# A change to a kernel

A Trainium2 kernel in Tile. Each change is traced through the code before it is run; then its result is given, and at the end why.

## The inputs

From the reference program:

~~~python
D_MODEL = 1024
BATCH = 1
SEQ = 256
DEPTH = 2
N_A_LAYERS = DEPTH // 2
N_B_LAYERS = DEPTH - N_A_LAYERS
ALPHA = (2.0 * DEPTH) ** 0.25
BETA = (8.0 * DEPTH) ** -0.25
LN_EPS = 1e-5
ROPE_THETA = 10000.0
NEG = -1e30
RET_HEADS = 4
RET_DK = D_MODEL // RET_HEADS
RET_DV = 2 * RET_DK
RET_CHUNK = 128
NSA_HEADS = 16
NSA_GROUPS = 4
NSA_REP = NSA_HEADS // NSA_GROUPS
NSA_DH = D_MODEL // NSA_HEADS
KV_W = NSA_GROUPS * NSA_DH
CMP_LEN = 32
CMP_STRIDE = 16
CMP_HIDDEN = 256
SLC_BLOCK = 64
SLC_TOPK = 16
WINDOW = 512
Q_BLOCK = 128
FORCE_BONUS = 1e3
N_EXPERTS = 16
N_EXPERT_GROUPS = 4
EXPERTS_PER_GROUP = N_EXPERTS // N_EXPERT_GROUPS
TOP_K = 2
D_EXPERT = 512
kernel_name = 'hybrid_retnet_nsa_moe'
~~~

The reference program's inputs, by name, type and shape:

~~~text
x: float32 [1, 256, 1024]
ret_w_in: float32 [1, 1024, 6144]
ret_w_out: float32 [1, 2048, 1024]
nsa_w_kv: float32 [1024, 1536]
cmp_pe_k: float32 [32, 64]
cmp_pe_v: float32 [32, 64]
cmp_k_w1: float32 [2048, 256]
cmp_k_w2: float32 [256, 64]
cmp_v_w1: float32 [2048, 256]
cmp_v_w2: float32 [256, 64]
nsa_w_in: float32 [1, 1024, 1072]
nsa_w_out: float32 [1, 1024, 1024]
router_w: float32 [1024, 16]
router_b: float32 [16]
moe_w_gate: float32 [2, 16, 1024, 512]
moe_w_up: float32 [2, 16, 1024, 512]
moe_w_down: float32 [2, 16, 512, 1024]
ln_mix_g: float32 [2, 1024]
ln_mix_b: float32 [2, 1024]
ln_ffn_g: float32 [2, 1024]
ln_ffn_b: float32 [2, 1024]
~~~

## The kernel

This version passes the check below. Parts that the changes do not touch are left out, as marked.

~~~python
from contextlib import ExitStack
import numpy as np
import concourse.bass as bass
import concourse.tile as tile
from concourse import mybir
from concourse.bass import ds
F32 = mybir.dt.float32
F32R = mybir.dt.float32r
BF16 = mybir.dt.bfloat16
I32 = mybir.dt.int32
AF = mybir.ActivationFunctionType
ALU = mybir.AluOpType
AX = mybir.AxisListType
PSUM = bass.MemoryType.PSUM
P = 128
ALPHA = float(np.float32(4.0 ** 0.25))
EPS = 1e-5
# ... lines 18 to 24 stand in the diff
N_RET, N_NSA = 32, 18
C_ID, C_TRI, C_IOTA, C_TIE, C_RANK, C_RV, C_N = 0, 128, 256, 320, 336, 352, 353
R_COS, R_SIN, R_DEC, R_N = 0, 256, 512, 512 + 4 * 384
N_CQ, N_SQ, N_CK, N_SK, N_M0, N_M1, N_M2, N_N = 0, 64, 192, 256, 384, 656, 784, 1056
W_RT, W_GT, W_K2, W_V2, W_PK, W_PV, W_LN, W_N = 0, 128, 512, 640, 768, 784, 800, 864
class Weights:
    def __init__(self, tc, ring, stage, srcs, depth, bufs):
        self.nc = tc.nc
        self.stage = stage
        self.srcs, self.bufs = srcs, bufs
        self.free = []
        self.lend(ring, depth, len(srcs))
        self.home = {}
# ... lines 38 to 56 stand in the diff
            self.pending[self.loaded] = {0, 1}
            self.loaded += 1
    def done(self, g):
        self.pending[g // 2].discard(g % 2)
        self.pump()
    def ahead(self, n=99, eng=None):
        while n and self.next < 2 * len(self.srcs) and self.next // 2 < self.loaded:
            g = self.next
            c, half = divmod(g, 2)
            r = self.raw[c][:, half * 1024:(half + 1) * 1024]
            if self.srcs[c][1][half]:
                self.parts[g] = (r, None)
# ... lines 69 to 76 stand in the diff
                self.staged += 1
                self.done(g)
                n -= 1
            self.next += 1
    def drop(self):
        g, plain = self.held.pop(0)
        if plain:
            self.done(g)
        else:
            self.staged -= 1
    def take(self, k):
        self.ahead()
        hi, lo = self.parts.pop(self.used)
        self.held.append((self.used, lo is None))
        self.used += 1
        v = lambda t: t.rearrange("p (k n) -> p k n", k=k)
        return v(hi), None if lo is None else v(lo)
    def get(self, k):
        while self.held:
            self.drop()
        return self.take(k)
def moe_order():
    o = []
    for e in range(NE + 1):
        if e < NE:
            o += [(e, j) for j in range(4)]
        if e > 0:
            o += [(e - 1, 4), (e - 1, 5)]
    return o
class Trunk:
    def __init__(self, ctx, tc, t, dbg=None):
        self.ctx, self.tc, self.nc, self.t = ctx, tc, tc.nc, t
        self.dbg = dbg or {}
        pool = lambda name, bufs, **k: ctx.enter_context(tc.tile_pool(name=name, bufs=bufs, **k))
# ... lines 111 to 120 stand in the diff
    def dump(self, name, ap):
        if name in self.dbg:
            self.nc.sync.dma_start(self.dbg[name], ap)
    def phase(self, name, **k):
        return self.tc.tile_pool(name=name, bufs=1, reuse_waits="tile", **k)
    def sums(self, pool, name):
        return [[pool.tile([P, 512], F32, tag=f"y{tb}{nh}", name=f"{name}_{tb}{nh}") for nh in range(2)] for tb in range(2)]
    def more_chunks(self, side, l):
        self.extra = self.tc.alloc_tile_pool(name=f"extra{l}", bufs=1, side=side, reuse_waits="tile")
        self.W.lend(self.extra, EXTRA, N_RET + 96 if l == 0 else len(self.W.srcs))
        self.W.pump()
    def right(self, name):
        return self.tc.alloc_tile_pool(name=name, bufs=1, side="right", reuse_waits="tile")
    def bank(self):
        self.nrot += 1
        pool = self.more if self.more is not None and self.nrot % 2 else self.rot
        return pool.tile([P, 512], F32, tag="b", name=f"bank{self.nrot}")
    def hilo(self, hi, lo, src):
        self.nc.scalar.copy(hi, src)
        self.nc.vector.tensor_sub(lo, src, hi.bitcast(F32))
    def setup(self, x):
# ... lines 142 to 147 left out
        self.rb = pp.tile([P, NE], F32, name="rb")
        self.W.pump()
        nc.gpsimd.dma_start(wsm, t["w_small"])
        nc.gpsimd.dma_start(self.rb, t["router_b"][None, :].to_broadcast([P, NE]))
        self.ident = cst[:, C_ID:C_ID + P]
# ... lines 153 to 155 left out
        nc.vector.tensor_copy(self.idb, self.ident)
# ... lines 157 to 159 left out
        self.two = pp.tile([P, 64], F32, name="two")
        nc.vector.tensor_add(self.two, self.ident[:, 0:64], self.ident[:, 64:128])
        nc.scalar.mul(self.ai, self.ident, ALPHA)
# ... lines 163 to 165 left out
    def rsqrt(self, pool, v, name):
        nc = self.nc
        n = v.shape[1]
        new = lambda c: pool.tile([P, n], F32, tag=f"rs_{c}{n}", name=f"{name}_{c}", bufs=2)
        a, d, y, q = new("a"), new("d"), new("y"), new("q")
        nc.vector.tensor_scalar_add(a, v, EPS)
        nc.vector.tensor_scalar(d, v, EPS, -0.5, op0=ALU.add, op1=ALU.mult)
        nc.vector.tensor_scalar(q.bitcast(I32), a.bitcast(I32), 1, None, op0=ALU.logical_shift_right)
        nc.vector.tensor_scalar(y.bitcast(I32), q.bitcast(I32), -1, 0x5F3759DF, op0=ALU.mult, op1=ALU.add)
        for _ in range(3):
            if n == 1:
                nc.vector.scalar_tensor_tensor(q, y, y, d, op0=ALU.mult, op1=ALU.mult)
# ... lines 178 to 180 left out
            nc.vector.scalar_tensor_tensor(y, q, 1.5, y, op0=ALU.add, op1=ALU.mult)
        return y
    def stats(self, pool, blocks, name):
        nc = self.nc
        n, m = len(blocks), len(blocks[0])
        st = pool.tile([P, n, m, 6], F32, tag=f"bn{n}{m}", name=f"{name}_st", bufs=2)
        mv = pool.tile([P, n, 2], F32, tag=f"bnmv{n}", name=f"{name}_mv", bufs=2)
        for i, parts in enumerate(blocks):
            for j, p in enumerate(parts):
                nc.vector.bn_stats(st[:, i, j, :], p)
            nc.vector.bn_aggr(mv[:, i, :], st[:, i])
        return mv, self.rsqrt(pool, mv[:, :, 1], name)
    def transpose_rows(self, src, dst):
        for j in range(0, 8, 2):
            b = self.bank()
            for jj in range(2):
                for tb in range(2):
                    self.nc.tensor.transpose(b[:, jj * 256 + tb * P:jj * 256 + tb * P + P],
                                             src[:, tb, (j + jj) * P:(j + jj + 1) * P], self.ident)
            dst(j, b.rearrange("p (a b) -> p a b", a=2))
    def proj_T(self, xh, xl):
        b = self.bank().rearrange("p (a b) -> p a b", a=2)
        for half in range(2):
            wh, wl = self.W.get(4)
            for kk in range(4):
                k = 4 * half + kk
                for m in range(2):
                    c = slice(m * P, m * P + P)
                    for i, (w, x) in enumerate(((wh, xh), (wh, xl), (wl, xh))):
                        self.nc.tensor.matmul(b[:, m, :], w[:, kk, c], x[:, k, :],
                                              start=(k == 0 and i == 0 and m == 0), stop=(k == 7 and i == 2 and m == 1))
        return b
    def proj(self, xh, xl):
        b = [self.bank(), self.bank()]
        for q in range(4):
            wh, wl = self.W.get(2)
            for kk in range(2):
                k = 2 * q + kk
                for tb in range(2):
                    c = slice(tb * P, tb * P + P)
                    for i, (x, w) in enumerate(((xh, wh), (xl, wh), (xh, wl))):
                        self.nc.tensor.matmul(b[tb], x[:, k, c], w[:, kk, :],
# ... lines 223 to 225 left out
        for tb in range(2):
            for nh in range(2):
                self.nc.tensor.matmul(y[tb][nh], self.ai, x[:, tb, nh * 512:nh * 512 + 512], start=True, stop=False)
    def out_step(self, x, w, y, tb, nh, last=False):
        c, n = slice(tb * P, tb * P + P), slice(nh * 512, nh * 512 + 512)
        for i, (a, b) in enumerate(((0, 0), (1, 0), (0, 1))):
            self.nc.tensor.matmul(y[tb][nh], x[a][:, c], w[b][:, 0, n], start=False, stop=last and i == 2)
    def proj_out(self, xh, xl, y):
        w = self.W.get(1)
        for tb in range(2):
            for nh in range(2):
                self.out_step((xh, xl), w, y, tb, nh)
    def out_tail(self, rows, y):
        while self.W.held:
            self.W.drop()
        ws = []
        def step(tb, nh):
            if not ws:
                ws.extend(self.W.take(1) for _ in rows)
            for i, (x, w) in enumerate(zip(rows, ws)):
                self.out_step(x, w, y, tb, nh, i == len(rows) - 1)
                if tb and nh:
                    self.W.drop()
        return step
    def retention(self, y):
# ... lines 251 to 256 left out
        with self.phase("x") as xp:
# ... lines 258 to 260 left out
            self.transpose_rows(x, lambda j, b: self.hilo(xh[:, j:j + 2, :], xl[:, j:j + 2, :], b))
# ... lines 262 to 273 left out
        def out_T(h, o, sg):
            for pr in range(2):
                b = self.bank().rearrange("p (a b) -> p a b", a=2)
                for d in range(2):
                    for tb in range(2):
                        nc.tensor.transpose(b[:, d, tb * P:tb * P + P],
                                            o[:, tb, (2 * pr + d) * P:(2 * pr + d + 1) * P], self.ident)
                gt = keep.tile([P, 2, 256], F32, tag="gt", name=f"gt{h}{pr}", bufs=1)
                nc.vector.tensor_mul(gt, b, sg[pr])
                self.hilo(gh[:, 2 * pr:2 * pr + 2, :], gl[:, 2 * pr:2 * pr + 2, :], gt)
        def gated(pool, h):
            return [pool.tile([P, 4, 256], F32R, tag=f"g{c}", name=f"g{c}{h}") for c in "hl"]
        prev = None
        for h in range(4):
            q = rope(self.proj_T(xh, xl), f"q{h}")
            if prev is not None:
                gh, gl = gated(keep, h - 1)
# ... lines 291 to 298 left out
            for tb in range(2):
                self.hilo(vh[:, tb, :], vl[:, tb, :], vb[tb])
            if h == 1:
                self.router(pool, 0)
            sb = self.bank()
# ... lines 304 to 312 left out
            self.hilo(smh, sml, sm)
            sg = []
            for pr in range(2):
                gbk = self.proj_T(xh, xl)
                s = keep.tile([P, 2, 256], F32, tag="sg", name=f"sg{h}{pr}", bufs=3)
                nc.scalar.activation(s, gbk, AF.Silu)
                sg.append(s)
            o = keep.tile([P, 2, 512], F32, tag="o", name=f"o{h}")
            obs = []
            for tb in range(2):
                ob = self.bank()
# ... lines 324 to 329 left out
                obs.append(ob)
# ... lines 331 to 336 left out
            for tb, ob in enumerate(obs):
                nc.vector.tensor_scalar(o[:, tb, :], ob, mv[:, tb, 0:1], rs[:, tb:tb + 1], op0=ALU.subtract, op1=ALU.mult)
# ... lines 339 to 342 left out
        gh, gl = gated(out, 3)
# ... lines 344 to 347 left out
    def router(self, pool, l):
        nc, pp = self.nc, self.pp
        wr = self.wsm[:, W_RT:W_RT + 128].rearrange("p (k e) -> p k e", k=8)
        g, b = [self.wsm[:, W_LN + 32 * l + o:W_LN + 32 * l + o + 8].unsqueeze(2).to_broadcast([P, 8, NE]) for o in (0, 8)]
        self.wp = pp.tile([P, 8, NE], F32, tag="wp", name=f"wp{l}")
        self.rsum = pp.tile([P, 2, NE], F32, tag="rsum", name=f"rsum{l}")
        wb = pool.tile([P, 8, NE], F32, name=f"wb{l}")
        su = pool.tile([P, 2, NE], F32, name=f"su{l}")
# ... lines 356 to 361 left out
        b = self.bank()
        nc.tensor.matmul(b[:, 0:2 * NE], one, su.rearrange("p a b -> p (a b)"), start=True, stop=True)
        nc.scalar.copy(self.rsum.rearrange("p a b -> p (a b)"), b[:, 0:2 * NE])
    def mix_norm(self, keep, pool, y, tail, hh, hl, l, acc):
# ... lines 366 to 368 left out
        st = pool.tile([P, 2, 2, 6], F32, name=f"mst{l}")
        mv = pool.tile([P, 2, 2], F32, name=f"mmv{l}")
        ex = pool.tile([P, 2, NE], F32, name=f"ex{l}")
# ... lines 372 to 374 left out
        def bn(tb, nh):
            nc.scalar.copy(half(r, tb, nh), y[tb][nh])
            nc.vector.bn_stats(st[:, tb, nh, :], y[tb][nh])
        def turn(tb, nh):
            b = self.bank()
            for k in range(4):
                nc.tensor.transpose(b[:, k * P:k * P + P], half(r, tb, nh)[:, k * P:k * P + P], self.ident)
            nc.scalar.copy(rT[tb][nh], b.rearrange("p (k t) -> p k t", k=4))
        def logits(tb, nh):
            if nh == 0:
                lg[tb] = self.bank()
            for k in range(4 * nh, 4 * nh + 4):
                nc.tensor.matmul(lg[tb][:, 0:NE], rT[tb][nh][:, k - 4 * nh, :], self.wp[:, k, :], start=(k == 0), stop=(k == 7))
        def dev(tb):
            rs[tb] = self.rsqrt(pool, mv[:, tb, 1:2], f"mx{l}{tb}")
        def minus(tb):
            nc.vector.scalar_tensor_tensor(ex[:, tb, :], self.rsum[:, 0], mv[:, tb, 0:1], lg[tb][:, 0:NE],
                                           op0=ALU.mult, op1=ALU.subtract)
            nc.vector.scalar_tensor_tensor(ex[:, tb, :], ex[:, tb, :], rs[tb], self.rsum[:, 1], op0=ALU.mult, op1=ALU.subtract)
        def norm(tb):
            def scale():
                nc.vector.scalar_tensor_tensor(r[tb], r[tb], mv[:, tb, 0:1], self.gb[:, 0, :],
                                               op0=ALU.subtract, op1=ALU.mult)
            def shift():
                nc.vector.scalar_tensor_tensor(h[tb], r[tb], rs[tb], self.gb[:, 1, :], op0=ALU.mult, op1=ALU.add)
            return scale, shift
        def low(tb):
            (nc.gpsimd if POOL and not tb else nc.vector).tensor_sub(hl[tb], h[tb], hh[tb].bitcast(F32))
        def dummy(f):
            nc.scalar.activation(st[0:1, 0, 0, 0:1], self.ident[0:1, 0:1], f)
# ... lines 405 to 409 left out
        nc.vector.bn_aggr(mv[:, 0, :], st[:, 0])
        dev(0)
        tail(1, 0)
        turn(0, 0)
        turn(0, 1)
# ... lines 415 to 422 left out
        self.W.ahead(POOL1, nc.gpsimd)
        nc.scalar.copy(hh[0], h[0])
        turn(1, 0)
        turn(1, 1)
# ... lines 427 to 431 left out
        nc.vector.bn_aggr(mv[:, 1, :], st[:, 1])
        norms[1][0]()
        low(0)
        self.W.ahead(POOL2, nc.gpsimd)
# ... lines 436 to 440 left out
        dummy(AF.Silu)
        norms[1][1]()
        nc.scalar.copy(hh[1], h[1])
        alpha(1)
        oh, rest = self.route(keep, pool, ex, l)
# ... lines 446 to 449 left out
        return y, oh, rest
    def route(self, keep, pool, ex, l):
        nc, cst = self.nc, self.cst
        aff = keep.tile([P, 2, NE], F32, name=f"aff{l}")
# ... lines 454 to 457 left out
        s = pool.tile([P, 2, NE], F32, name=f"s{l}")
        nc.vector.tensor_tensor(s, aff, self.rb[:, None, :].to_broadcast([P, 2, NE]), op=ALU.add)
        tie = cst[:, C_TIE:C_TIE + 16].rearrange("p (i j) -> p i j", i=4)
        def rank(v, n, name):
# ... lines 462 to 464 left out
            nc.vector.scalar_tensor_tensor(a, a, 2.0 ** 64, tie[:, None, :, :].to_broadcast([P, n, 4, 4]),
                                           op0=ALU.mult, op1=ALU.is_gt)
# ... lines 467 to 471 left out
        nc.vector.scalar_tensor_tensor(top, r1, 2.0, s8, op0=ALU.is_lt, op1=ALU.mult)
# ... lines 473 to 477 left out
        ch = keep.tile([P, 2, NE], BF16, name=f"ch{l}")
        nc.vector.scalar_tensor_tensor(ch.rearrange("p t (g i) -> p (t g) i", g=4), r2.unsqueeze(2).to_broadcast([P, 8, 4]), 1.0, sel,
                                       op0=ALU.is_lt, op1=ALU.mult)
        pb = self.bank()
        nc.tensor.matmul(pb[:, 0:NE], self.trib, ch[:, 0, :], start=True, stop=True)
        nc.tensor.matmul(pb[:, NE:2 * NE], self.oneb, ch[:, 0, :], start=True, stop=False)
        nc.tensor.matmul(pb[:, NE:2 * NE], self.trib, ch[:, 1, :], start=False, stop=True)
        pos = self.pos = keep.tile([P, 2, NE], F32, name=f"pos{l}")
        nc.vector.scalar_tensor_tensor(flat(pos), pb[:, 0:2 * NE], 1.0, flat(ch), op0=ALU.add, op1=ALU.mult)
        def weights():
            cb = self.bank()
            nc.tensor.matmul(cb[:, 0:NE], self.oneb, ch[:, 0, :], start=True, stop=False)
            nc.tensor.matmul(cb[:, 0:NE], self.oneb, ch[:, 1, :], start=False, stop=True)
            cnt = keep.tile([P, 1], F32, name=f"cnt{l}")
            nc.vector.tensor_reduce(cnt, cb[:, 0:NE], axis=AX.X, op=ALU.max)
            self.cnt = keep.tile([P, 1], I32, name=f"cnti{l}")
            nc.vector.tensor_copy(self.cnt, cnt)
            w = self.w = keep.tile([P, 2, NE], F32, name=f"w{l}")
            nc.vector.tensor_mul(w, aff, ch)
            ws = keep.tile([P, 2], F32, name=f"ws{l}")
            nc.vector.tensor_reduce(ws, w, axis=AX.X, op=ALU.add)
            nc.vector.reciprocal(ws, ws)
            nc.vector.tensor_tensor(w, w, ws.unsqueeze(2).to_broadcast([P, 2, NE]), op=ALU.mult)
        return self.one_hot(keep, 0, l), weights
    def one_hot(self, pool, g, l):
        o = pool.tile([P, 2, 4, 64], F32R, tag="oh", name=f"oh{l}_{g}", bufs=1)
        for tb in range(2):
# ... lines 505 to 508 left out
    def experts(self, pool, keep, oh0, rest, hh, hl, y, l):
        nc = self.nc
        iota = self.cst[:, C_IOTA:C_IOTA + 64]
        oh, oT, xT, ws = {0: oh0}, {}, {}, {}
        def gather_step(g, j, b, ps):
            for i, (hx, tb) in ps:
                for jj in range(2):
# ... lines 516 to 524 stand in the diff
                return [lambda j=j: gather_step(g, j, bank(), ps) for j in range(0, 8, 2)]
# ... lines 526 to 543 stand in the diff
            for i in range(2):
                for tb in range(2):
                    pair = oh[g][:, tb, 2 * i:2 * i + 2, :].bitcast(F32).rearrange("p e s -> p (e s)")
                    nc.tensor.transpose(b[:, (2 * i + tb) * P:(2 * i + tb + 1) * P], pair, self.ident)
# ... lines 548 to 628 stand in the diff
                                            pe[:, 0, :].unsqueeze(2).to_broadcast([P, 2, 64]), op=ALU.is_equal)
                    b = self.bank()
                    for j in range(8):
                        n = 0
                        for tb in range(2):
                            for hx in (hh, hl):
                                nc.tensor.matmul(b[:, j * 64:j * 64 + 64], hx[tb][:, j * P:j * P + P], o[:, tb],
                                                 start=(n == 0), stop=(n == 3))
                                n += 1
# ... lines 638 to 711 stand in the diff
            hh, hl = [[pool.tile([P, 1024], F32R, name=f"h{c}{l}{tb}") for tb in range(2)] for c in "hl"]
            with self.phase(f"route{l}") as rp:
                y, oh, rest = self.mix_norm(pool, rp, y, self.out_tail(rows, y), hh, hl, l, acc)
            keep.release()
            with self.phase(f"exp{l}") as ep:
                self.experts(ep, pool, oh, rest, hh, hl, y, l)
                if l == 1:
# ... lines 719 to 721 left out
    def norm_rows(self, pool, y, name):
# ... lines 723 to 725 left out
        nc.vector.scalar_tensor_tensor(mr, mv[:, :, 0], -1.0, rs, op0=ALU.mult, op1=ALU.mult)
        n = pool.tile([P, 2, 1024], F32, tag="xT", name=f"{name}_n", bufs=2)
        for nh in range(2):
            c = slice(nh * 512, nh * 512 + 512)
            nc.scalar.activation(n[:, 0, c], y[0][nh], AF.Identity, bias=mr[:, 0:1], scale=rs[:, 0:1])
            nc.vector.tensor_scalar(n[:, 1, c], y[1][nh], mv[:, 1, 0:1], rs[:, 1:2], op0=ALU.subtract, op1=ALU.mult)
# ... lines 732 to 735 left out
    def next_rows(self, pool, y, res, hTh, hTl):
# ... lines 737 to 740 left out
        for j in range(0, 8, 2):
            b = self.bank().rearrange("p (a b) -> p a b", a=2)
            t = pool.tile([P, 2, 256], F32, tag="nt", name=f"nt{j}", bufs=2)
            for jj in range(2):
                for tb in range(2):
                    nc.tensor.transpose(b[:, jj, tb * P:tb * P + P], n[:, tb, (j + jj) * P:(j + jj + 1) * P], self.ident)
                nc.scalar.activation(t[:, jj], b[:, jj], AF.Identity, bias=self.wsm[:, o + 8 + j + jj:o + 9 + j + jj],
                                     scale=self.wsm[:, o + j + jj:o + 1 + j + jj])
            nc.vector.tensor_copy(hTh[:, j:j + 2, :], t)
            nc.vector.tensor_sub(hTl[:, j:j + 2, :], t, hTh[:, j:j + 2, :].bitcast(F32))
        for tb in range(2):
# ... lines 752 to 756 left out
        for tb in range(2):
# ... lines 758 to 761 left out
    def nsa(self, pool, norm, keep_hT):
# ... lines 763 to 771 left out
        def rope(b, q, tb, n, out, pr):
# ... lines 773 to 777 left out
            nc.vector.tensor_tensor(t1[:, 0:n].rearrange("p h a d -> p (h a) d"),
                                    b.rearrange("p h (a d) -> p (h a) d", a=2),
                                    cos[:, None, :].to_broadcast([P, 2 * n, 32]), op=ALU.mult)
            for a in range(2):
                nc.vector.tensor_tensor(t2[:, 0:n, a], bv[:, :, 1 - a],
                                        sin[:, None, a * 32:a * 32 + 32].to_broadcast([P, n, 32]), op=ALU.mult)
# ... lines 784 to 786 left out
        with self.tc.tile_pool(name="more", bufs=4, space=PSUM, reuse_waits="tile") as self.more:
            with self.phase("nkv") as pr:
# ... lines 789 to 794 left out
                for half in range(2):
# ... lines 796 to 802 left out
                    for tb in range(2):
# ... lines 804 to 806 left out
                        self.hilo(qs[:, :, 0, :], qs[:, :, 1, :], q)
                        def turn(half=half, tb=tb, qs=qs):
                            for hh in range(2):
                                b = self.bank()
                                for i in range(4):
                                    nc.tensor.transpose(b[:, i * P:i * P + P],
                                                        qs[:, 4 * hh + i].rearrange("p a b -> p (a b)").bitcast(F32), self.ident)
                                (nc.scalar.copy if hh else nc.vector.tensor_copy)(
                                    QT[half][:, 4 * hh:4 * hh + 4, tb * P:tb * P + P],
                                    b.rearrange("p (h t) -> p h t", h=4))
                        turns.append(turn)
# ... lines 818 to 827 left out
    def shared_kv(self, pool, pr, rope, hTh, hTl, KH, KL, VS, gates):
# ... lines 829 to 834 left out
        for tb in range(2):
# ... lines 836 to 839 left out
            nc.scalar.copy(kv2[1][:, tb], bv[:, 1].unsqueeze(2).to_broadcast([P, 4, 2, 64]))
        def turn_cmp():
            for a in range(2):
                for gp in range(2):
                    b = self.bank()
                    for gg in range(2):
                        for tb in range(2):
                            nc.tensor.transpose(b[:, gg * 256 + tb * P:gg * 256 + tb * P + P],
                                                flat(kv2[a][:, tb, 2 * gp + gg]), self.ident)
                    bv = b.rearrange("p (g t) -> p g t", g=2)
                    nc.vector.tensor_copy(KC[0:64, a, 2 * gp:2 * gp + 2, :], bv[0:64])
                    nc.scalar.copy(KC[64:128, a, 2 * gp:2 * gp + 2, 0:255], bv[64:128, :, 1:256])
        def keys(br, bs):
            turns = []
            for tb in range(2):
# ... lines 855 to 860 left out
                self.hilo(kh, kl, kb)
                nc.scalar.copy(VS[:, br, tb], bv[:, 1])
                def turn(tb=tb, kh=kh, kl=kl):
                    col = ((128, 0), (272, 400))[br][tb]
                    for src, dst, eng in ((kh, KH, nc.scalar.copy), (kl, KL, nc.vector.tensor_copy)):
                        b = self.bank()
                        for g in range(4):
                            nc.tensor.transpose(b[:, g * P:g * P + P], flat(src[:, g]).bitcast(F32), self.ident)
                        eng(dst[:, :, col:col + P], b.rearrange("p (g t) -> p g t", g=4))
                turns.append(turn)
            return turns
        def blocks(a):
# ... lines 873 to 882 left out
            self.hilo(bst[:, :, 0, 0:60], bst[:, :, 1, 0:60], bf)
            return bst
        def hidden(a, bst):
            b = self.bank()
            for q in range(4):
                wh, wl = self.W.get(4)
                for kk in range(4):
                    j = 4 * q + kk
                    nc.tensor.matmul(b[:, 0:256], flat(bst[:, j]), wh[:, kk, :], start=(j == 0), stop=False)
                    nc.tensor.matmul(b[:, 0:256], flat(bst[:, j]), wl[:, kk, :], start=False, stop=(j == 15))
            c = pr.tile([64, 256], F32, tag="cf", name=f"cf{a}", bufs=2)
            nc.scalar.copy(c, b[64:128, 0:256])
            nc.vector.tensor_add(c, b[0:64, 0:256], c)
            return c
# ... lines 897 to 905 left out
        ck = hidden(0, bst)
# ... lines 907 to 912 left out
        self.hilo(wgh, wgl, wg.rearrange("p (k n) -> p k n", k=8))
        gb = self.bank()
# ... lines 915 to 918 left out
        nc.scalar.activation(ge, gb[0:48, 0:256], AF.Exp, scale=-1.0)
        cv = hidden(1, bst)
        def small(VC):
            b = self.bank()
            for tb in range(2):
                nc.tensor.transpose(b[:, tb * 48:tb * 48 + 48], ge[:, tb * P:tb * P + P], self.ident[0:48, 0:48])
# ... lines 925 to 928 left out
            b = self.bank()
            for a, c in enumerate((ck, cv)):
                nc.scalar.activation(c, c, AF.Gelu_apprx_tanh)
                for m in range(2):
                    nc.tensor.transpose(b[:, a * 128 + m * 64:a * 128 + m * 64 + 64], c[:, m * P:m * P + P], self.ident[0:64, 0:64])
# ... lines 934 to 940 left out
            b = self.bank()
# ... lines 942 to 946 left out
            for o in (0, 64):
                nc.scalar.copy(KH[o:o + 64, :, 256:271], bv)
            for o in (0, 64):
                nc.vector.tensor_sub(KL[o:o + 64, :, 256:271], bv, KH[0:64, :, 256:271].bitcast(F32))
            b = self.bank()
            for m in range(2):
                nc.tensor.matmul(b[:, 0:64], hv[:, m].rearrange("p g n -> p (g n)"), w2[1][:, m, :], start=(m == 0), stop=(m == 1))
            for g in range(4):
                nc.scalar.copy(VC[:, g, :], b[32 * g:32 * g + 16, 0:64])
        return small
    def attention(self, ap, rot2, QT, KH, KL, VS, VC, gates, mk, oTh, oTl):
        nc = self.nc
        class Unit:
# ... lines 960 to 975 left out
            def scores(u, r):
                lhs = QT[u.g // 2][:, 4 * (u.g % 2) + r, u.qb * P:u.qb * P + P]
                runs = [(0, 0, 256, 272, 128), (256, 256, 272, 400, 272)] if u.qb else [(0, 128, 272, 0, 272)]
                for off, kc, kn, mc, ml in runs:
                    b = self.bank()
# ... lines 981 to 983 left out
                    for k, (lo, hi) in u.cols.items():
                        if off <= lo < off + kn:
                            u.s[r, k] = v = b[:, lo - off:hi - off]
                            nc.vector.tensor_reduce(u.mn[:, r, k:k + 1], v, axis=AX.X, op=ALU.min)
            def exps(u, r):
                for k, (lo, hi) in u.cols.items():
                    nc.scalar.activation(u.pt[:, r, lo:hi], u.s.pop((r, k)), AF.Exp, bias=u.mn[:, r, k:k + 1],
                                         scale=-1.0, accum_out=u.sm[:, r, k:k + 1])
            def weigh(u):
# ... lines 993 to 995 left out
                if u.qb == 0:
                    nc.vector.tensor_scalar(u.cf[:, :, 0], u.cf[:, :, 0], self.cst[:, C_RV:C_RV + 1], None, op0=ALU.mult)
            def scale(u, r):
                for k, (lo, hi) in u.cols.items():
                    nc.vector.tensor_scalar(u.pt[:, r, lo:hi], u.pt[:, r, lo:hi], u.cf[:, r, k:k + 1], None, op0=ALU.mult)
            def turn(u, t):
                c, v = u.tiles[t]
                kn = v.shape[0]
                b = rot2.tile([P, 512], F32, tag="t", name=f"tb{u.i}_{t}")
                for r in range(4):
                    slot = (r % 2) * 2 + r // 2
                    nc.tensor.transpose(b[0:kn, slot * P:slot * P + P], u.pt[:, r, c:c + kn], self.ident)
                u.pT[t] = ap.tile([P, 512], F32, tag="pT", name=f"pT{u.i}_{t}", bufs=3)
                (nc.vector.tensor_copy if t == 0 else nc.scalar.copy)(u.pT[t][0:kn], b[0:kn])
            def values(u, t):
# ... lines 1011 to 1017 left out
                if t == len(u.tiles) - 1:
                    o = u.ob[:, 0:256].rearrange("p (a t) -> p a t", a=2)
                    qc = slice(u.qb * P, u.qb * P + P)
                    self.hilo(oTh[:, 2 * u.g:2 * u.g + 2, qc], oTl[:, 2 * u.g:2 * u.g + 2, qc], o)
        us = {}
        for t in range(-2, 8):
# ... lines 1024 to 1027 left out
            if t >= 0:
                u = us[t]
                n = len(u.tiles)
                a = [lambda t=t, u=u: u.turn(t) for t in range(n)]
                b = [lambda t=t, u=u: u.values(t) for t in range(n)]
                back = a[:2] + [x for p in zip(b, a[2:]) for x in p] + b[-2:]
            for r in range(4):
# ... lines 1035 to 1042 left out
                if 0 <= t + 1 < 8:
                    us[t + 1].scale(r)
# ... lines 1045 to 1048 left out
    def run(self):
# ... lines 1050 to 1057 left out
        hTh, hTl = [keep.tile([P, 8, 256], F32R, name=f"hT{c}") for c in "hl"]
# ... lines 1059 to 1078 left out
def _tables():
# ... lines 1080 to 1085 left out
    cst[:, C_TIE:C_TIE + 16] = np.where(np.arange(4)[None, :] < np.arange(4)[:, None], -2.0 ** -90, 0).reshape(-1)
# ... lines 1087 to 1102 left out
    for tb in range(2):
        ct, st = c[tb * P:tb * P + P], s[tb * P:tb * P + P]
        nsa[:, N_CK + 32 * tb:N_CK + 32 * tb + 32] = ct
        nsa[:, N_SK + 64 * tb:N_SK + 64 * tb + 64] = np.concatenate([-st, st], 1)
# ... lines 1107 to 1114 left out
def _layout(v):
    rows = lambda w: np.ascontiguousarray(w.reshape(-1, P, w.shape[1]).transpose(1, 0, 2)).reshape(P, -1)
# ... lines 1117 to 1130 left out
        d += wide(wkv[:, 512 * i:512 * i + 512])
    for w in (v["cmp_k_w1"], v["cmp_v_w1"]):
        d += [rows(w[:1024]), rows(w[1024:])]
    for i in range(2):
        d += wide(nin[:, 512 * i:512 * i + 512])
    for i in range(4):
        d += [rows(nout[256 * i:256 * i + 256])]
# ... lines 1138 to 1145 stand in the diff
                           + [v[f"ln_{n}_{c}"][l].reshape(8, P).T for l in range(2) for n in ("mix", "ffn") for c in "gb"], 1)
    ln = np.stack([np.stack([v[f"ln_{k}_g"][l], v[f"ln_{k}_b"][l]]) for l in range(2) for k in ("mix", "ffn")])
    return {"x": v["x"], "w_dense": np.stack(d), "w_moe": wm, "w_small": small, "router_b": v["router_b"], "ln_rows": ln}
def kernel(**inputs):
    import concourse.bacc as bacc
    from concourse.bass_utils import run_bass_kernel_spmd
    ins = _layout({k: np.asarray(a) for k, a in inputs.items()})
    ins.update(_tables())
# ... lines 1154 to 1164 left out
~~~

## The check

Each version is built for the chip and then run in the instruction-level simulator with its race detector on. The run must end, and the outputs must be finite and agree with the reference within bounds. A version can fail by a data race, a semaphore race, a deadlock, NaN or inf, wrong values, a read of memory that it has not written, or a refusal by the build. The simulator fills memory that was never written with NaN and refuses most reads of bytes that still belong to an earlier tile. Tile gives a tile its slot at its first write; tiles of one tag take their slots in the order in which the code first writes them, while other ready work may be reordered; a deadlock over slots is found when the kernel is built.

## Change 1, to the kernel above

~~~diff
--- before.py
+++ after.py
@@ -18,7 +18,6 @@
 NEG = 1e30
 NE = 16
 DEPTH, EXTRA, BUFS, TAIL = 7, 5, 4, 4
-PLAIN = ((3, 5), (3, 5))
 POOL = 1
 POOL1, POOL2 = 2, 2
 NCMP = 15
@@ -38,19 +37,22 @@
         self.loaded = self.freed = self.next = self.used = self.staged = 0
         self.raw, self.parts, self.pending = {}, {}, {}
         self.held = []
-    def lend(self, pool, n, end):
-        self.free += [(pool, n, end)] * n
+    def lend(self, pool, n, end, tag="raw"):
+        self.free += [(pool, n, end, tag)] * n
     def pump(self):
         while self.freed in self.pending and not self.pending[self.freed]:
             del self.pending[self.freed], self.raw[self.freed]
-            self.free.append(self.home.pop(self.freed))
+            place = self.home.pop(self.freed)
+            self.staged -= place[0] is self.stage
+            self.free.append(place)
             self.freed += 1
         while self.loaded < len(self.srcs):
             place = next((f for f in self.free if self.loaded < f[2]), None)
-            if place is None:
+            if place is None or place[0] is self.stage and self.staged == self.bufs:
                 break
             self.free.remove(place)
-            t = place[0].tile([P, 2048], F32, tag="raw", name=f"raw{self.loaded}", bufs=place[1])
+            self.staged += place[0] is self.stage
+            t = place[0].tile([P, 2048], F32, tag=place[3], name=f"raw{self.loaded}", bufs=place[1])
             self.nc.sync.dma_start(t, self.srcs[self.loaded][0])
             self.home[self.loaded] = place
             self.raw[self.loaded] = t
@@ -69,8 +71,8 @@
             elif self.staged == self.bufs:
                 return
             else:
-                hi = self.stage.tile([P, 1024], F32R, tag="whi", name=f"whi{g}")
-                lo = self.stage.tile([P, 1024], F32R, tag="wlo", name=f"wlo{g}")
+                t = self.stage.tile([P, 2, 1024], F32R, tag="st", name=f"st{g}", bufs=self.bufs)
+                hi, lo = t[:, 0], t[:, 1]
                 self.nc.scalar.copy(hi, r)
                 (eng or self.nc.vector).tensor_sub(lo, r, hi.bitcast(F32))
                 self.parts[g] = (hi, lo)
@@ -111,10 +113,10 @@
         self.pp = pool("persist", 1)
         wd, wm = t["w_dense"], t["w_moe"]
         dense = lambda a, b: [(wd[i], (False, False)) for i in range(a, b)]
-        moe = lambda l: [(wm[l, e, j], (False, j in PLAIN[e % len(PLAIN)])) for e, j in moe_order()]
+        moe = lambda l: [(wm[l, e, j], (True, True)) for e, j in moe_order()]
         srcs = dense(0, N_RET) + moe(0) + dense(N_RET, N_RET + N_NSA) + moe(1)
         depth, bufs = DEPTH, BUFS
-        self.W = Weights(tc, pool("ring", 1), pool("stage", bufs), srcs, depth, bufs)
+        self.W = Weights(tc, pool("ring", 1), pool("stage", 1), srcs, depth, bufs)
         self.rot = pool("rot", 4, space=PSUM)
         self.more = None
         self.nrot = 0
@@ -516,9 +518,9 @@
                     c = slice((j + jj) * P, (j + jj) * P + P)
                     nc.tensor.matmul(b[:, jj], hx[tb][:, c], oh[g][:, tb], start=(i == 0 and jj == 0), stop=(i == 3 and jj == 1))
             if ps[-1][0] == 3:
-                self.hilo(xT[g][:, :, j:j + 2, 0, :], xT[g][:, :, j:j + 2, 1, :], b.rearrange("p a e s -> p e a s"))
+                (nc.vector.tensor_copy if j % 4 else nc.scalar.copy)(xT[g][:, :, j:j + 2, :], b.rearrange("p a e s -> p e a s"))
         def gather(g):
-            xT[g] = pool.tile([P, 4, 8, 2, 64], F32R, tag="xT", name=f"xT{l}_{g}", bufs=2)
+            xT[g] = pool.tile([P, 4, 8, 64], F32, tag="xT", name=f"xT{l}_{g}", bufs=2)
             ps = list(enumerate(((hh, 0), (hl, 0), (hh, 1), (hl, 1))))
             bank = lambda: self.bank().rearrange("p (a e s) -> p a e s", a=2, e=4)
             if g:
@@ -526,18 +528,16 @@
             bs = [bank() for _ in range(4)]
             for j, b in enumerate(bs):
                 gather_step(g, 2 * j, b, ps[:3])
-            self.W.ahead(1)
             for j, b in enumerate(bs):
                 gather_step(g, 2 * j, b, ps[3:])
         def weigh(g):
             b = self.bank()
             for i in range(4):
                 for tb in range(2):
-                    nc.tensor.matmul(b[0:64, i:i + 1], oh[g][:, tb, i, :].bitcast(F32),
+                    nc.tensor.matmul(b[64:128, i:i + 1], oh[g][:, tb, i, :].bitcast(F32),
                                      self.w[:, tb, 4 * g + i:4 * g + i + 1], start=(tb == 0), stop=(tb == 1))
             ws[g] = pool.tile([P, 4], F32, tag="wsl", name=f"wsl{l}_{g}", bufs=2)
-            for o in (0, 64):
-                nc.vector.tensor_copy(ws[g][o:o + 64], b[0:64, 0:4])
+            nc.vector.tensor_copy(ws[g][64:128], b[64:128, 0:4])
         def turn_hot(g):
             oT[g] = pool.tile([P, 2, 2, 2, P], F32R, tag="oT", name=f"oT{l}_{g}", bufs=1)
             b = self.bank()
@@ -548,81 +548,65 @@
             for r in range(2):
                 for o in (0, 64):
                     nc.scalar.copy(oT[g][o:o + 64, r], b[64 * r:64 * r + 64].rearrange("p (i t s) -> p i t s", i=2, t=2))
-        def product(x, b, q, n, fill=()):
-            wh, wl = self.W.get(2)
+        def both(x, w, b, first, last):
+            for i in range(2):
+                nc.tensor.matmul(b[64 * i:64 * i + 64, :], x, w[:, i, :], start=first, stop=last)
+        def gate_up(e, fill=()):
+            b = self.bank()
             fill = list(fill)
-            for kk in range(2):
-                k = 2 * q + kk
-                xk = x(k)
-                if wl is None:
-                    nc.tensor.matmul(b, xk.bitcast(F32), wh[:, kk, :], start=(k == 0), stop=(k == 2 * n - 1))
-                else:
-                    nc.tensor.matmul(b, xk, wh[:, kk, :], start=(k == 0), stop=False)
-                    nc.tensor.matmul(b, xk, wl[:, kk, :], start=False, stop=(k == 2 * n - 1))
+            for k in range(8):
+                both(xT[e // 4][:, e % 4, k, :], self.W.get(2)[0], b, k == 0, k == 7)
                 if fill:
                     fill.pop(0)()
-            for f in fill:
-                f()
-        def up_proj(e, tag, fill=()):
-            x = xT[e // 4][:, e % 4]
-            b = self.bank()
-            fill = list(fill)
-            for q in range(4):
-                product(lambda k: x[:, k].rearrange("p a b -> p (a b)"), b, q, 4, fill[2 * q:2 * q + 2])
-            c = pool.tile([P, 512], F32, tag=tag, name=f"{tag}{l}_{e}", bufs=1)
-            nc.scalar.copy(c, b)
-            return c
-        def fold(c):
+            return b
+        def gated(b, w, t):
+            nc.scalar.activation(t[64:128], b[0:64], AF.Silu)
+            nc.vector.scalar_tensor_tensor(t[0:64], b[64:128], w, t[64:128], op0=ALU.mult, op1=ALU.mult)
+        def hidden(e, b):
+            t = pool.tile([P, 512], F32, tag="sh", name=f"sh{l}_{e}", bufs=1)
+            gated(b, ws[e // 4][64:128, e % 4:e % 4 + 1], t)
+            return t
+        def turn(t, hT):
             b = self.bank()
             for k in range(4):
-                nc.tensor.matmul(b[:, k * 64:k * 64 + 64], c[:, k * P:k * P + P], self.two, start=True, stop=True)
-            return b[:, 0:256]
-        def gated(e, c):
-            s = pool.tile([P, 256], F32, tag="sT", name=f"sT{l}_{e}", bufs=1)
-            nc.scalar.activation(s, fold(c), AF.Silu)
-            return s
-        def turn(e, c, s):
-            p = pool.tile([P, 256], F32, tag="hp", name=f"hp{l}_{e}", bufs=1)
-            nc.vector.tensor_mul(p, fold(c), s)
-            hT = pool.tile([P, 4, 2, 64], F32R, tag="hT", name=f"hT{l}_{e}", bufs=1)
-            pv = p.rearrange("p (k s) -> p k s", k=4)
-            self.hilo(hT[:, :, 0, :], hT[:, :, 1, :], pv)
-            return hT
+                nc.tensor.transpose(b[:, k * 64:k * 64 + 64], t[0:64, k * P:k * P + P], self.ident[0:64, 0:64])
+            nc.scalar.copy(hT, b[:, 0:256].rearrange("p (k s) -> p k s", k=4))
         def down(e, hT):
-            dh = pool.tile([P, 2, 512], F32R, tag="dh", name=f"dh{l}_{e}", bufs=1)
-            dl = pool.tile([P, 2, 512], F32R, tag="dl", name=f"dl{l}_{e}", bufs=1)
-            w = ws[e // 4][:, e % 4:e % 4 + 1]
-            for nh in range(2):
-                b = self.bank()
-                for q in range(2):
-                    product(lambda k: hT[:, k].rearrange("p a b -> p (a b)"), b, q, 2)
-                nc.scalar.activation(dh[:, nh, :], b, AF.Identity, scale=w)
-                nc.vector.scalar_tensor_tensor(dl[:, nh, :], b, w, dh[:, nh, :].bitcast(F32), op0=ALU.mult, op1=ALU.subtract)
-            return dh, dl
-        def scatter(e, dh, dl, last):
+            b = self.bank()
+            for k in range(4):
+                both(hT[:, k, :], self.W.get(2)[0], b, k == 0, k == 3)
+            d = []
+            for i in range(2):
+                t = pool.tile([P, 512], F32R, tag=f"d{i}", name=f"d{i}{l}_{e}", bufs=1)
+                hi, lo = t[64 * i:64 * i + 64], t[64 - 64 * i:128 - 64 * i]
+                self.hilo(hi, lo, b[64 * i:64 * i + 64, :])
+                d.append(t)
+            return d
+        def scatter(e, d, last):
             o = oT[e // 4][:, e % 2, e % 4 // 2]
-            def step(tb, nh, d):
-                nc.tensor.matmul(y[tb][nh], o[:, tb, :], d[:, nh, :], start=False, stop=last and d is dl)
-            return [lambda a=(tb, nh, d): step(*a) for nh in range(2) for tb in range(2) for d in (dh, dl)]
+            return [lambda tb=tb, nh=nh: nc.tensor.matmul(y[tb][nh], o[:, tb, :], d[nh], start=False, stop=last)
+                    for tb in range(2) for nh in range(2)]
         def overflow():
-            raw = pool.tile([P, 2, 2048], F32, tag="xT", name=f"o_raw{l}", bufs=2)
-            xt = pool.tile([P, 8, 64], F32, tag="cu", name=f"o_xt{l}", bufs=1)
-            d = pool.tile([64, 2, 512], F32, tag="dl", name=f"o_d{l}", bufs=1)
-            hT = pool.tile([P, 4, 64], F32, tag="sT", name=f"o_hT{l}", bufs=1)
-            ot = pool.tile([64, 2, P], F32, tag="hp", name=f"o_oT{l}", bufs=1)
-            hs = pool.tile([64, 2, 512], F32, tag="dh", name=f"o_hs{l}", bufs=1)
-            h, s = hs[:, 0], hs[:, 1]
+            work = pool.tile([P, 2048], F32, tag="xT", name=f"o_work{l}", bufs=2)
+            w = work[:, 0:1024].rearrange("p (i n) -> p i n", i=2)
+            xt = work[:, 1024:1536].rearrange("p (j s) -> p j s", j=8)
+            hT = work[:, 1536:1792].rearrange("p (k s) -> p k s", k=4)
+            ot = work[0:64, 1792:2048].rearrange("p (a t) -> p a t", a=2)
+            sh = pool.tile([P, 512], F32, tag="sh", name=f"o_sh{l}", bufs=1)
+            d = [pool.tile([P, 512], F32, tag=f"d{i}", name=f"o_d{i}{l}", bufs=1) for i in range(2)]
             o = pool.tile([P, 2, 64], F32R, tag="od", name=f"o_oh{l}", bufs=1)
             pe = pool.tile([P, 2, 2], F32, name=f"o_pe{l}")
-            wsl = pool.tile([64, 1], F32, name=f"o_ws{l}")
+            wsl = pool.tile([P, 1], F32, name=f"o_ws{l}")
             most = nc.values_load(self.cnt[0:1, 0:1], min_val=0, max_val=2 * P)
             with self.tc.If(most > 64), self.tc.For_i(0, NE, 1) as e:
                 nc.vector.tensor_copy(pe[:, 0, :], self.pos[:, :, ds(e, 1)])
                 nc.vector.tensor_copy(pe[:, 1, :], self.w[:, :, ds(e, 1)])
-                def load(i):
-                    for j in range(2):
-                        nc.gpsimd.dma_start(raw[:, j], self.t["w_moe"][l, ds(e, 1), 2 * i + j])
-                    return raw.rearrange("p j (k n) -> p (j k) n", n=512)
+                def products(x, n, first):
+                    b = self.bank()
+                    for k in range(n):
+                        nc.gpsimd.dma_start(work[:, 0:1024], self.t["w_moe"][l, ds(e, 1), first + k // 2, :, k % 2 * 1024:k % 2 * 1024 + 1024])
+                        both(x[:, k, :], w, b, k == 0, k == n - 1)
+                    return b
                 for win in range(1, 4):
                     nc.vector.tensor_scalar_add(pe[:, 0, :], pe[:, 0, :], -64.0)
                     nc.vector.tensor_tensor(o, iota[:, None, :].to_broadcast([P, 2, 64]),
@@ -638,74 +622,52 @@
                     nc.vector.tensor_copy(xt, b.rearrange("p (j s) -> p j s", j=8))
                     b = self.bank()
                     for tb in range(2):
-                        nc.tensor.matmul(b[0:64, 0:1], o[:, tb].bitcast(F32), pe[:, 1, tb:tb + 1], start=(tb == 0), stop=(tb == 1))
-                    nc.vector.tensor_copy(wsl, b[0:64, 0:1])
-                    for i in range(2):
-                        w = load(i)
-                        b = self.bank()
-                        for k in range(8):
-                            nc.tensor.matmul(b[0:64, :], xt[:, k, :], w[:, k, :], start=(k == 0), stop=(k == 7))
-                        if i == 0:
-                            nc.scalar.activation(s, b[0:64, :], AF.Silu)
-                        else:
-                            nc.vector.scalar_tensor_tensor(h, b[0:64, :], wsl, s, op0=ALU.mult, op1=ALU.mult)
-                    b = self.bank()
-                    for k in range(4):
-                        nc.tensor.transpose(b[:, k * 64:k * 64 + 64], h[:, k * P:k * P + P], self.ident[0:64, 0:64])
-                    nc.vector.tensor_copy(hT, b[:, 0:256].rearrange("p (k s) -> p k s", k=4))
+                        nc.tensor.matmul(b[64:128, 0:1], o[:, tb].bitcast(F32), pe[:, 1, tb:tb + 1], start=(tb == 0), stop=(tb == 1))
+                    nc.vector.tensor_copy(wsl[64:128], b[64:128, 0:1])
+                    gated(products(xt, 8, 0), wsl[64:128], sh)
+                    turn(sh, hT)
                     b = self.bank()
                     for tb in range(2):
                         nc.tensor.transpose(b[0:64, tb * P:tb * P + P], o[:, tb].bitcast(F32), self.ident)
                     nc.vector.tensor_copy(ot, b[0:64, 0:256].rearrange("p (a t) -> p a t", a=2))
-                    w = load(2)
+                    b = products(hT, 4, 4)
                     for nh in range(2):
-                        b = self.bank()
-                        for k in range(4):
-                            nc.tensor.matmul(b[0:64, :], hT[:, k, :], w[:, 4 * nh + k, :], start=(k == 0), stop=(k == 3))
-                        nc.vector.tensor_copy(d[:, nh, :], b[0:64, :])
+                        nc.vector.tensor_copy(d[nh][0:64], b[64 * nh:64 * nh + 64, :])
                         for tb in range(2):
-                            nc.tensor.matmul(y[tb][nh], ot[:, tb, :], d[:, nh, :], start=False, stop=False)
+                            nc.tensor.matmul(y[tb][nh], ot[:, tb, :], d[nh][0:64], start=False, stop=False)
         gather(0)
-        self.W.ahead(2)
         rest()
-        c = up_proj(0, "cg")
+        b = gate_up(0)
         weigh(0)
         turn_hot(0)
-        u = up_proj(0, "cu")
-        s = gated(0, c)
-        pend = late = None
+        t = hidden(0, b)
+        d = late = None
         todo = []
-        def some():
-            if todo:
-                todo.pop(0)()
         for e in range(NE):
             g = e // 4 + 1
             if e % 4 == 1 and g < 4:
                 oh[g] = self.one_hot(keep, g, l)
                 todo += gather(g) + [lambda g=g: weigh(g)]
-            fill = scatter(e - 1, *pend, False) if e else []
+            hT = pool.tile([P, 4, 64], F32, tag="hT", name=f"hT{l}_{e}", bufs=1)
+            fill = (scatter(e - 1, d, False) if e else []) + [lambda: turn(t, hT)]
             if e + 1 < NE:
-                c = up_proj(e + 1, "cg", fill)
+                b = gate_up(e + 1, fill + todo[:3])
+                todo = todo[3:]
             else:
                 for f in fill:
                     f()
-            hT = turn(e, u, s)
             if e % 4 == 0 and e:
                 turn_hot(e // 4)
             if e == 4:
                 overflow()
-            some()
             if e + 1 < NE:
-                u = up_proj(e + 1, "cu")
-                s = gated(e + 1, c)
-            some()
-            pend = down(e, hT)
-            some()
+                t = hidden(e + 1, b)
+            d = down(e, hT)
             if l == 1 and e > 11 and self.W.loaded == len(self.W.srcs) and not late:
                 late = pool.tile([P, 2, 1024], F32, tag="xT", name="gb3", bufs=2)
                 nc.sync.dma_start(late, self.t["ln_rows"][3:4].to_broadcast([P, 2, 1024]))
         self.gb = late
-        for f in scatter(NE - 1, *pend, True):
+        for f in scatter(NE - 1, d, True):
             f()
     def ffn(self, y, rows, keep, acc, l):
         with self.phase(f"ffn{l}") as pool:
@@ -1138,8 +1100,8 @@
     assert len(d) == N_RET + N_NSA
     wm = np.empty((2, NE, 6, P, 2048), np.float32)
     for i, n in enumerate(("moe_w_gate", "moe_w_up")):
-        wm[:, :, 2 * i:2 * i + 2] = v[n].reshape(2, NE, 2, 4, P, 512).transpose(0, 1, 2, 4, 3, 5).reshape(2, NE, 2, P, 2048)
-    wm[:, :, 4:6] = v["moe_w_down"].reshape(2, NE, 4, P, 2, 512).transpose(0, 1, 4, 3, 2, 5).reshape(2, NE, 2, P, 2048)
+        wm[:, :, 0:4].reshape(2, NE, 4, P, 2, 2, 512)[:, :, :, :, :, i] = v[n].reshape(2, NE, 4, 2, P, 512).transpose(0, 1, 2, 4, 3, 5)
+    wm[:, :, 4:6] = v["moe_w_down"].reshape(2, NE, 2, 2, P, 1024).transpose(0, 1, 2, 4, 3, 5).reshape(2, NE, 2, P, 2048)
     pe = lambda w: np.ascontiguousarray(w.reshape(16, 2 * 64).T)
     small = np.concatenate([rows(v["router_w"]), rows(nin[:, 1024:]), rows(v["cmp_k_w2"]), rows(v["cmp_v_w2"]),
                             pe(v["cmp_pe_k"]), pe(v["cmp_pe_v"])]
~~~

### Trace

1. Hunks in diff order.
 - Constants: `PLAIN` goes.
 - `Weights.lend/pump`: places become 4-tuples with a tag, plus `staged` accounting for a place whose pool is `self.stage`.
 - `ahead`: `whi`/`wlo` merge into one `st` tile [P,2,1024] with `bufs=self.bufs`.
 - `Trunk`: all MoE halves are plain, and the stage pool has bufs 1.
 - `gather`: `xT` becomes [P,4,8,64] F32.
 - `weigh`: output moves to partitions 64..127.
 - `both/gate_up/gated/hidden/turn/down/scatter`: one bank holds gate and up, or the two column halves of down; tags `sh`, `hT`, `d0`, `d1`.
 - `overflow`: shared `work` tile on tag `xT`.
 - Main loop: new order of fills, `turn` and `hidden`.
 - `_layout`: new chunk layout for `w_moe`.

2. Ring. Does any place have the stage as its pool? The printed calls are `self.lend(ring, depth, len(srcs))` and `self.W.lend(self.extra, EXTRA, ...)`, and an unchanged call cannot name the new tag. Each place unpacks as `(pool, n, end, tag)` with tag `raw`, `bufs=place[1]`. `place[0] is self.stage` is false, so `self.staged -= False` subtracts 0 and the count behaves as before.

3. Stage. Old size: 4 × (4096 + 4096) = 32768 bytes. New: 4 × 8192 = 32768 bytes. `hi, lo = t[:, 0], t[:, 1]` are [P,1024], which `v` can split. `scalar.copy` writes hi and `tensor_sub` writes lo, so both halves exist before a matmul reads them. `staged == bufs` still stops at four, and `drop` lowers the count after the matmuls of that half are emitted.

4. Weight order. `moe_order` gives expert 0 four chunks, then e's four and (e-1)'s two. The code calls `gate_up(0)` (8 halves), then per trip `gate_up(e+1)` (8) and `down(e)` (4). At e=15 only `down(15)` runs, against the (15,4),(15,5) that end the list. Every half is taken in order. Fills never call `W.get`. Plain halves no longer limit `next`, so it may run into dense chunks near the end of layer 0. There `staged` reaches 4 and `ahead` returns, and MoE needs no stage slot, so no cycle appears.

5. Layout. `wm[:, :, 0:4].reshape(2, NE, 4, P, 2, 2, 512)` only splits the last axis of a strided slice, so it is a view and the assignment reaches `wm`. The indexed left side is (2,NE,4,P,2,512); the right side transposes (2,NE,4,2,P,512) to the same. Half b of chunk j holds rows (2j+b)·128+p as [gate 512 | up 512]. `get(2)` gives w[:, i, :], i=0 gate, i=1 up. Down: half b of chunk a is rows (2a+b)·128+p, 1024 columns, i the column half. k runs 0..3. Both match.

6. `both`. x is [P,64] F32, w [P,512] F32, output `b[64*i:64*i+64]`. Does the second `start` erase the first group? The Trainium skill's PSUM page says `first_mm` clears the bank only on the quadrants written: i=0 clears quadrants 0,1 and i=1 clears 2,3. The groups stay independent. The output start 64 is a legal column tile position, and different column tiles may share a bank. In `weigh` the four column groups each finish before the next starts.

7. `gated`. ACT reads b[0:64] into t[64:128]. DVE reads PSUM b[64:128], scalar ws[64:128] and SBUF t[64:128], and writes t[0:64]. There is one PSUM tensor input, and all inputs start at 64. `ws[g][64:128]` was written by `weigh`; the lower half is never read. `weigh(0)` precedes `hidden(0)`. The routing weight now multiplies before the linear down product, giving the same result.

8. `turn`: t[0:64, 128 columns] with the 64×64 identity gives [128,64] at k·64; k=3 ends at 256. `lambda: turn(t, hT)` binds late: does it see a newer t? It runs inside `gate_up(e+1)` and `t = hidden(e+1, b)` comes afterwards, so it sees expert e's.

9. `down`. For i=0 hi is t[0:64], lo t[64:128]; for i=1 swapped. Each d tile is fully written. The sub's inputs both start at 64·i; only the output moves, as the kernel's PSUM-to-other-half copies also do. `oT` has the one-hot in both halves, so 128-row contraction yields hi+lo. Expert 4g+2i+r uses `oT[g][:, r, i]`: e%2 and e%4//2. The operands are F32R written as F32R.

10. Fills. `gate_up` pops at most eight. At e=1: four scatters, one turn, three of five todo items, total 8. At e=2: 4+1+2=7. No item is lost. xT[1] is complete and ws[1] is written at e=2; `gate_up(4)` and `hidden(4)` come at e=3. Groups 2 and 3 repeat at e=5,6 and e=9,10.

11. Single-slot tags. `sh`: turn(e) reads before hidden(e+1) writes. `hT`: down(e) reads before the next turn. `d0/d1`: scatter(e-1) lies in gate_up(e+1), before down(e). `oT`: at e=4 scatter(3) is emitted before turn_hot(1). `oh`: turn_hot(1) at e=4 precedes one_hot(2) at e=5.

12. `xT`, two slots of 8192 bytes, every user 8192. xT0 is last read by gate_up(3) at e=2. `work` comes at e=4, with xT1 alive. xT2 at e=5 can take the slot of `work`. xT3 at e=9 follows xT1's last read at e=6. `gb3` from e=13 follows xT2's last read at e=10. No cycle with free slots.

13. PSUM banks, four in `rot`. During `gate_up(2)` b is held while turn and three gather steps each use one. Those are evacuated at once, and b's own readers need no later PE work. At e=4 b of `gate_up(5)` lives across the whole of `overflow`, which is a discrete unit. Does it need b's slot? The unit's banks are used one after another (gather, weight, products, turn, transpose, products), so three free slots serve if a slot comes from a free pool. A strict rotation would hang here, with b read only after the block. Tile is described as allocating from a free pool, so this closes with some doubt.

14. `overflow` bodies. Bytes of `work`: 0..1023 weights, 1024..1535 xt, 1536..1791 hT, 1792..2047 ot, disjoint. Each DMA over the weight region follows the matmuls reading it, which Tile orders. `first + k // 2` gives 0..3 for gate/up and 4..5 for down. `d[nh][0:64]` is written by `tensor_copy` before the matmul with `ot`. `wsl[64:128]` is written before use.

15. Gather and end. `xT[g][:, :, j:j+2, :]` is [P,4,2,64], as is the rearranged bank; j = 0, 2, 4, 6 covers all eight. The final scatter sets stop on one matmul per y bank. F32 products replace split ones, so accuracy does not fall. SBUF use shrinks.

16. Weighing. No read precedes its write and no index strays. The riskiest new access is the bank b of `gate_up(5)` across `overflow`, closed by free-pool allocation with at most one other bank needed at a time. Next is the two-group bank in `both`, closed by the quadrant rule. A pass is the forecast.

Verdict before the run: it passes the check (chance of passing: 80 in 100).

### Result

The version deadlocked.

~~~text
DeadlockException: Deadlock detected!
Tile bank85_2615 (needed by I-2598, BassTileConditionalBlock from kernel.py::601) is waiting for a slot of tag 'b' of pool 'rot' (bufs=4); only 1 of that tag's slots is held (by bank82_2532), but this control-flow block can't start until as many are free as its body uses.
If the tiles on a line above must be live at the same time, raise bufs= for their tag or give some of them another tag.
  line 1123, in kernel: with tile.TileContext(nc) as tc:
~~~

## Why change 1 failed

Another version passed the same check. Against the failing version:

~~~diff
--- before.py
+++ after.py
@@ -592,7 +592,6 @@
             xt = work[:, 1024:1536].rearrange("p (j s) -> p j s", j=8)
             hT = work[:, 1536:1792].rearrange("p (k s) -> p k s", k=4)
             ot = work[0:64, 1792:2048].rearrange("p (a t) -> p a t", a=2)
-            sh = pool.tile([P, 512], F32, tag="sh", name=f"o_sh{l}", bufs=1)
             d = [pool.tile([P, 512], F32, tag=f"d{i}", name=f"o_d{i}{l}", bufs=1) for i in range(2)]
             o = pool.tile([P, 2, 64], F32R, tag="od", name=f"o_oh{l}", bufs=1)
             pe = pool.tile([P, 2, 2], F32, name=f"o_pe{l}")
@@ -624,8 +623,8 @@
                     for tb in range(2):
                         nc.tensor.matmul(b[64:128, 0:1], o[:, tb].bitcast(F32), pe[:, 1, tb:tb + 1], start=(tb == 0), stop=(tb == 1))
                     nc.vector.tensor_copy(wsl[64:128], b[64:128, 0:1])
-                    gated(products(xt, 8, 0), wsl[64:128], sh)
-                    turn(sh, hT)
+                    gated(products(xt, 8, 0), wsl[64:128], d[0])
+                    turn(d[0], hT)
                     b = self.bank()
                     for tb in range(2):
                         nc.tensor.transpose(b[0:64, tb * P:tb * P + P], o[:, tb].bitcast(F32), self.ident)
@@ -658,10 +657,10 @@
                     f()
             if e % 4 == 0 and e:
                 turn_hot(e // 4)
+            if e + 1 < NE:
+                t = hidden(e + 1, b)
             if e == 4:
                 overflow()
-            if e + 1 < NE:
-                t = hidden(e + 1, b)
             d = down(e, hT)
             if l == 1 and e > 11 and self.W.loaded == len(self.W.srcs) and not late:
                 late = pool.tile([P, 2, 1024], F32, tag="xT", name="gb3", bufs=2)
~~~

At e=4, `b = gate_up(5)` takes a `rot` bank that only `t = hidden(e + 1, b)` reads, and that call comes after `overflow()`. Counting from bank82 as that bank fits the message: `turn` takes 83, `turn_hot(1)` 84, and the first bank inside the block is 85.

The deciding rule comes from the message: the control-flow block cannot start until as many slots of tag `b` are free as its body uses. The body opens six banks per window over three windows, 18 tiles on `bufs=4`, so it likely wants all four slots. bank82 holds one.

`hidden(5)` likely cannot run ahead of the block to free it. It writes tag `sh` (`bufs=1`), and `o_sh` of the block is first written earlier in the code. So the block waits for bank82, bank82 for `hidden(5)`, and `hidden(5)` for the block.

The repair cures this. Hunk 3 reads the bank before the block. `t` of expert 5 then stays live across it in the only `sh` slot, so hunks 1 and 2 drop `o_sh` and use `d[0]`. `d[0]` is free there: `scatter(3)` was emitted in `gate_up(5)` and `down(4)` comes later. Hunk 3 alone would likely deadlock on `sh`; not run.

In the passing kernel before the change, `up_proj` copied its bank out with `nc.scalar.copy(c, b)` before `overflow()`.

On a chip. The build stops while the instructions are being ordered, so no program exists and nothing reaches a chip.

The trace in hindsight. Step 13 went wrong. It saw that "b of `gate_up(5)` lives across the whole of `overflow`" and then closed with "three free slots serve", treating the block's banks as taken one after another. That assumed a block is granted slots tile by tile. Its own words "a discrete unit" pointed the other way, and the body's six `self.bank()` tiles per window, three windows, on `bufs=4` gave the demand. Step 16 repeats the error when it closes the access with "at most one other bank needed at a time".

Step 11 compared `turn(e)` with `hidden(e+1)` on `sh` but left out `o_sh`, which is also tag `sh` with one slot and stands between `turn(4)` and `hidden(5)`. That is the edge that likely pins the bank's reader behind the block.

Step 12 says `gb3` is taken from e=13; `e > 11` allows e=12. Its conclusion stands, since xT2 is last read in `gate_up(11)` at e=10. Step 14 calls the ranges of `work` bytes; they are F32 elements, and they are disjoint all the same. Step 15's "SBUF use shrinks" was asserted without a sum.

To carry over. When a change moves the last reader of a rotating tile past an `If` or `For_i` block that uses the same tag, count the block's whole demand for that tag, up to its `bufs`, as needed at entry, and check whether the reader's own output shares a single-slot tag with a tile in the block.
